# A change to a kernel

A Trainium2 kernel in raw Bass. Each change is traced through the code before it is run; then its result is given, and at the end why.

## The inputs

From the reference program:

~~~python
D_MODEL = 1024
BATCH = 1
SEQ = 512
DEPTH = 2
MIX_WIDTH = D_MODEL
HEAD_DIM = 64
N_HEADS_DIFF = MIX_WIDTH // (4 * HEAD_DIM)
N_HEADS_FOX = MIX_WIDTH // (2 * HEAD_DIM)
DIFF_WIDTH = N_HEADS_DIFF * 2 * HEAD_DIM
FOX_WIDTH = N_HEADS_FOX * HEAD_DIM
IN_WIDTH = 3 * DIFF_WIDTH + 3 * FOX_WIDTH + N_HEADS_FOX
ROT_DIM = HEAD_DIM // 4
ROPE_THETA = 500000.0
Q_BLOCK = 128
D_FF = ((8 * D_MODEL // 3 + 255) // 256) * 256
EPS = 1e-6
NEG_INF = -1e30
DEPTH_2 = 1
SB_HEADS = 8
SB_HEAD_DIM = 64
SB_WIDTH = SB_HEADS * SB_HEAD_DIM
HG_HEADS = 4
HG_KEY_DIM = 128
HG_VAL_DIM = 128
HG_KEY_WIDTH = HG_HEADS * HG_KEY_DIM
HG_WIDTH = HG_HEADS * HG_VAL_DIM
HG_CHUNK = 64
MIX_WIDTH_2 = SB_WIDTH + HG_WIDTH
FFN_HIDDEN = -(-8 * D_MODEL // (3 * 256)) * 256
IN_SIZES = (SB_WIDTH, SB_WIDTH, SB_WIDTH, HG_KEY_WIDTH, HG_KEY_WIDTH,
            HG_WIDTH, HG_WIDTH, D_MODEL, D_MODEL)
IN_WIDTH_2 = sum(IN_SIZES)
_drawn_inputs = setup_inputs
def setup_inputs(seed=0):
    out = dict(first_inputs(seed))
    for name, value in second_inputs(seed + 1).items():
        if name != "x":
            out[name + "_2"] = value
    return out
def setup_inputs(seed=0):
    import zlib
    import numpy as np
    out = dict(_drawn_inputs(seed))
    spreads = {}
    factors = {'norm1_g_2': 8.0,
     'q_norm_g_2': 26.425,
     'k_norm_g_2': 27.515,
     'lb_table_2': 8.0,
     'hg_norm_g_2': 8.0,
     'norm2_g_2': 7.617}
    for name, (base, spread) in spreads.items():
        noise = np.random.default_rng([zlib.crc32(name.encode()), seed]).standard_normal(out[name].shape)
        drawn = base * np.exp(spread * noise) if base else spread * noise
        out[name] = __import__('jax').numpy.asarray(drawn.astype(out[name].dtype))
    for name, factor in factors.items():
        out[name] = (out[name] * factor).astype(out[name].dtype)
    return out
~~~

## The kernel

This version passes the check below. Parts that the changes do not touch are left out, as marked.

~~~python
import math
from contextlib import ExitStack
import numpy as np
import concourse.bass as bass
from concourse import mybir
F32 = mybir.dt.float32
F32R = mybir.dt.float32r
BF16 = mybir.dt.bfloat16
I32 = mybir.dt.int32
ALU = mybir.AluOpType
ACT = mybir.ActivationFunctionType
AX = mybir.AxisListType
P = 128
SEQ = 512
D = 1024
DEPTH = 2
T = SEQ // P
KD = D // P
CW = 512
F = 2816
KF = F // P
HD = 64
NEG = -1.0e30
EPS = 1e-6
ROT = 8
THETA = 500000.0
LAM_INIT = [0.8 - 0.6 * math.exp(-0.3 * l) for l in range(DEPTH)]
R = 4
LEVELS = 7
EXP_TABLE = "natural_log_exp_and_others"
TWO_PI = []
# ... lines 32 to 39 left out
ROUND = 1.5 * 2 ** 23
# ... lines 41 to 59 left out
UPTO = 0
AFTER = LEVELS + 1
BEFORE = LEVELS + 2
ONES = LEVELS + 3
STAGES = []
# ... lines 65 to 67 left out
LAP0 = {}
_at = 0
for _name, _n in STAGES:
    LAP0[_name] = _at
    _at += _n
LAPS = dict(STAGES)
FFN_SEEN = {"ffn0": 0, "ffn1": 11, "ffn2": 22}
SETS = {"in": (3, 3), "out": (1, 1), "ffn": (0, 0), "down": (1, 1), "in2": (6, 5), "branch": (2, 2), "out2": (1, 0)}
# ... lines 76 to 81 left out
DOWN_SUBS = [2] * 7 + [1, 1] + [2] * 3
assert sum(DOWN_SUBS) == KF
def build(nc, x, positions, attn_pre_g, w_in, forget_bias, lam_q1, lam_k1, lam_q2, lam_k2, diff_sub_g,
# ... lines 85 to 88 left out
    with ctx:
        def sb(name, shape, dt=F32, scope=ctx):
            return scope.enter_context(nc.sbuf_tensor(name, shape, dt))
        def sem(name):
            return ctx.enter_context(nc.semaphore(name))
        X = sb("X", [P, T, D])
# ... lines 95 to 97 left out
        SUMS = sb("SUMS", [P, LEVELS + 4, P])
        PAIRS = sb("PAIRS", [P, LEVELS + 1, P], BF16)
        ident = sb("ident", [P, P])
        ident_b = sb("ident_b", [P, P], BF16)
        causal_b = sb("causal_b", [P, P], BF16)
        G = sb("G", [P, D])
# ... lines 104 to 109 left out
        small = sb("small", [P, 6, 32])
# ... lines 111 to 128 left out
        def at1(a, *dims):
            return view(R1, a, dims)
        def at2(a, *dims):
            return view(R2, a, dims)
        def view(tensor, a, dims):
            n = int(np.prod(dims))
            ap = tensor[:, a:a + n]
            if len(dims) == 2:
                return ap.rearrange("p (a b) -> p a b", b=dims[1])
            if len(dims) == 3:
                return ap.rearrange("p (a b c) -> p a b c", b=dims[1], c=dims[2])
            return ap
        XN = at2(0, T, D)
        QA = at2(0, T, CW)
        KA = at2(2048, T, CW)
        MIX = XN
        VA = at2(4096, T, 4, 129)
        QB = at2(6160, T, 8, 66)
        KB = at2(8272, T, 8, 66)
        VB = at2(10384, T, 8, 65)
        QAT = at2(12464, 4, SEQ)
        KAT = at2(14512, 4, SEQ)
# ... lines 151 to 154 left out
        SQ = at2(19888, T, CW)
        rot = at2(16560, 4, T, ROT * 8)
        QBT = at1(0, 8, SEQ)
        KBT = at1(4096, 8, SEQ)
# ... lines 159 to 162 left out
        QS, KS, VS = at2(0, T, CW), at2(2048, T, CW), at2(4096, T, CW)
        QH, KEY, LOGF, VAL, GG = (at2(6144 + 2048 * n, T, CW) for n in range(5))
        GATE_SB, GATE_HG = at2(16384, T, D), at2(20480, T, D)
        QST, KST, QHT, KHT = (at1(2048 * n, 4, SEQ) for n in range(4))
        sb_l = [at2(6144 + 512 * n, 1, SEQ)[:, 0, :] for n in range(3)] + [XN[:, n, CW:D] for n in range(3)]
        sb_sp = at2(7680, 2, 1280)
        NE = LEVELS + 2
# ... lines 170 to 182 left out
        causal_f = at2(12448, P)
        pairs_f = at2(12576, LEVELS + 1, P)
        lam_in = at2(13600, DEPTH * 4, HD)
        lam_s = at2(14112, 8)
        lam_t = at2(14120, DEPTH * 2, HD)
        PS = ctx.enter_context(nc.psum_tensor("PS", [P, 8, 512], F32))
        x_in = [sem(f"x_in{t}") for t in range(T)]
        const_in = sem("const_in")
        gain_in = sem("gain_in")
        raw_in = [sem(f"raw_in{r}") for r in range(R)]
        up_in = [sem(f"up_in{r}") for r in range(R)]
        hi_ready, lo_ready, w_used = sem("hi_ready"), sem("lo_ready"), sem("w_used")
        evac = [sem("evac0"), sem("evac1")]
        xn_ready, ts_mm, ts_hi, ts_lo = sem("xn_ready"), sem("ts_mm"), sem("ts_hi"), sem("ts_lo")
        x_ready, sq_done, ss_ready, y0_ready = sem("x_ready"), sem("sq_done"), sem("ss_ready"), sem("y0_ready")
        yg_done, tile_done, half_sq, base_ready, rstd_ready = (
            sem(n) for n in ("yg_done", "tile_done", "half_sq", "base_ready", "rstd_ready"))
        silu_done, h_mul, h_hi, h_lo = sem("silu_done"), sem("h_mul"), sem("h_hi"), sem("h_lo")
        trig_done, lam_dots, lam_exps = sem("trig_done"), sem("lam_dots"), sem("lam_exps")
        small_consts, fw_done, first_in, lb_in = sem("small_consts"), sem("fw_done"), sem("first_in"), sem("lb_in")
        dve_step, act_step, pool_step = sem("dve_step"), sem("act_step"), sem("pool_step")
        qk2_done = sem("qk2_done")
        f_mm, f_copied, f_turned, f_biased, f_log, f_gate, c_mm, c_placed = (sem(n) for n in ("f_mm", "f_copied", "f_turned", "f_biased", "f_log", "f_gate", "c_mm", "c_placed"))
        tr_mm, tr_act, tr_dve = sem("tr_mm"), sem("tr_act"), sem("tr_dve")
        s_mm, max_done, exp_done, pt_mm, pt_ev, o_mm, o_norm = (
            sem(n) for n in ("s_mm", "max_done", "exp_done", "pt_mm", "pt_ev", "o_mm", "o_norm"))
        out_done = sem("out_done")
        lb_max, lb_exp, lb_done = sem("lb_max"), sem("lb_exp"), sem("lb_done")
        sig_done, qk_copied, qk_sq, log_done, f_sum = (sem(n) for n in ("sig_done", "qk_copied", "qk_sq", "log_done", "f_sum"))
        z_mm, l_done, sp_done, rest_mm, arg_done, w_exp, w_mask, av_mm, av_ev = (
            sem(n) for n in ("z_mm", "l_done", "sp_done", "rest_mm", "arg_done", "w_exp", "w_mask", "av_mm", "av_ev"))
        e_mm, e_exp, qe_done, ke_done, a_mm, a_sum, ket_mm, ket_ev, kv_mm, state_done, oh_mm, oh_ev = (
# ... lines 215 to 219 left out
        TS_OF = {"in0": 0, "out0": 1, "ffn0": 2, "in1": 3, "out1": 4, "ffn1": 5, "in2": 6, "branch2": 7, "out2": 8, "ffn2": 9}
# ... lines 221 to 223 left out
            weights[f"out{l}"] = w_out[l]
            weights[f"ffn{l}"] = (w_gate[l], w_up[l])
            weights[f"down{l}"] = w_down[l]
        weights["in2"] = w_in_2[0]
        weights["branch2"] = w_branch_2[0]
        weights["out2"] = w_out_2[0]
        weights["ffn2"] = (w_ffn_gate_2[0], w_ffn_up_2[0])
        weights["down2"] = w_ffn_down_2[0]
        def is_down(stage):
            return stage.startswith("down")
        def first_set(stage):
            return 1 if is_down(stage) else 0
        def is_ffn(stage):
            return stage.startswith("ffn")
        TAIL = 1
        POOL_SCALES = 2
        TILED = ["out0", "down0", "out1", "down1", "out2", "down2"]
        def wait_tile(engine, stage, t):
            if t < T - 1:
                engine.wait_ge(tile_done, (T - 1) * TILED.index(stage) + t + 1)
            else:
                engine.wait_ge(w_used, 4 * (LAP0[stage] + LAPS[stage]))
        DIFF_SUMS, DIFF_ROOT = 43, 49
        def lap_subs(stage, lap3):
            return DOWN_SUBS[4 * lap3:4 * lap3 + 4] if is_down(stage) else [2] * 4
        items1 = []
        for h in range(4):
            cols = slice(h * P, (h + 1) * P)
            items1 += [(QA[:, :, cols], P, QAT[:, h, :], HD ** -0.5), (KA[:, :, cols], P, KAT[:, h, :], 1.0)]
        for h in range(8):
            items1 += [(QB[:, :, h, :], 66, QBT[0:66, h, :], HD ** -0.5), (KB[:, :, h, :], 66, KBT[0:66, h, :], 1.0)]
# ... lines 255 to 265 left out
        hg_units = [(i, h) for i in range(T) for h in range(4)]
# ... lines 267 to 271 left out
        def states_before(u):
            return min(u, 4 * (T - 1))
        block = ctx.enter_context(nc.Block())
        @block.sync
        def _(sp):
            for t in range(T):
                sp.dma_start(X[:, t, :], x[0, t * P:(t + 1) * P, :]).then_inc(x_in[t], 16)
            def load_lap(stage, lap, chunk, lap3):
                row = P * sum(sum(lap_subs(stage, before)) for before in range(lap3))
                for r, subs in enumerate(lap_subs(stage, lap3)):
                    rows = slice(row, row + subs * P)
                    row += subs * P
                    if lap is not None:
                        sp.wait_ge(lo_ready, 4 * (lap - 1) + r + 1)
                    if is_ffn(stage):
                        gate, up = weights[stage]
# ... lines 288 to 325 left out
                if is_down(stage):
                    with sp.Fori(0, 2) as chunk:
                        for lap3 in range(3):
                            load_lap(stage, LAP0[stage] + chunk * 3 + lap3, chunk, lap3)
                else:
                    with sp.Fori(first, laps) as chunk:
                        load_lap(stage, LAP0[stage] + chunk, chunk, 0)
            sp.wait_ge(final_ready, 1)
            sp.dma_start(out[0, :, 0:CW].rearrange("(t p) n -> p t n", p=P), X[:, :, 0:CW]).then_inc(out_done, 16)
            for t in range(T):
                sp.wait_ge(final_ready, t + 2)
                sp.dma_start(out[0, t * P:(t + 1) * P, CW:D], X[:, t, CW:D]).then_inc(out_done, 16)
            sp.wait_ge(out_done, 16 * (T + 1))
        @block.gpsimd
        def _(pool):
            def lo_lap(stage, lap, lap3, slots=range(R)):
                for r in slots:
                    subs = lap_subs(stage, lap3)[r]
                    pool.wait_ge(hi_ready, 4 * lap + r + 1)
                    nc.gpsimd.tensor_tensor(w_lo[:, r, 0:subs, :], raw[:, r, 0:subs, :],
                                            w_hi[:, r, 0:subs, :].bitcast(F32), ALU.subtract).then_inc(lo_ready, 1)
            norms = 0
            for stage, laps in STAGES:
                if is_down(stage):
                    with pool.Fori(0, 2) as chunk:
                        for lap3 in range(3):
                            lo_lap(stage, LAP0[stage] + chunk * 3 + lap3, lap3)
                elif stage[:-1] in ("in", "ffn") and stage != "in0":
                    lo_lap(stage, LAP0[stage], 0, range(TAIL))
                    for t in range(POOL_SCALES):
                        pool.wait_ge(rstd_ready, POOL_SCALES * norms + t + 1)
                        nc.gpsimd.tensor_scalar(XN[:, t, :], X[:, t, :], small[:, 5, t:t + 1], None,
                                                ALU.mult).then_inc(xn_ready, 1)
                    norms += 1
                    lo_lap(stage, LAP0[stage], 0, range(TAIL, R))
                    with pool.Fori(1, laps) as chunk:
                        lo_lap(stage, LAP0[stage] + chunk, 0)
                elif stage in ("out0", "out1"):
                    l = int(stage[-1])
                    lo_lap(stage, LAP0[stage], 0)
                    mixed = MIX[:, :, 0:CW]
                    pool.wait_ge(o_norm, len(units1) * l + 32)
                    nc.gpsimd.tensor_tensor(SQ, mixed, mixed, ALU.mult).then_inc(diff_sq, 1)
                    pool.wait_ge(diff_rstd, l + 1)
                    for t in range(T):
                        row = MIX[:, t, 0:CW].rearrange("p (h d) -> p h d", h=4)
                        nc.gpsimd.tensor_tensor(row, row, small[:, 5, 4 * t:4 * t + 4].unsqueeze(2).to_broadcast([P, 4, P]),
                                                ALU.mult).then_inc(xn_ready, 1)
                    lo_lap(stage, LAP0[stage] + 1, 0)
                elif stage != "branch2":
                    with pool.Fori(0, laps) as chunk:
                        lo_lap(stage, LAP0[stage] + chunk, 0)
                else:
                    lo_lap(stage, LAP0[stage], 0)
                    for u in range(len(units2)):
                        pool.wait_ge(w_exp, u + 1)
                        diag = sb_l[u % 6][:, 0:P]
                        nc.gpsimd.tensor_tensor(diag, diag, SUMS[:, BEFORE, :], ALU.mult).then_inc(w_mask, 1)
                    for u, (i, h) in enumerate(hg_units):
                        pool.wait_ge(e_exp, u + 1)
                        if u >= 2:
                            pool.wait_ge(oh_mm, u - 1)
                        nc.gpsimd.tensor_tensor(
                            hg_k[u % 2], hg_e[u % 2][:, 1:NE, :],
                            KHT[:, h, i * P:(i + 1) * P].unsqueeze(1).to_broadcast([P, LEVELS + 1, P]),
                            ALU.mult).then_inc(ke_done, 1)
                    lo_lap(stage, LAP0[stage] + 1, 0)
        @block.scalar
        def _(act):
            steps = [0]
            roots = [0]
            def link(ins):
                steps[0] += 1
                ins.then_inc(act_step, 1)
                act.wait_ge(act_step, steps[0])
            def hi_lap(stage, lap, lap3=0, ffn_lap=None, slots=range(R)):
                for r in slots:
                    subs = lap_subs(stage, lap3)[r]
                    act.wait_ge(raw_in[r], 16 * lap + 16)
                    if is_ffn(stage):
                        act.wait_ge(up_in[r], 16 * ffn_lap + 16)
                    if not (isinstance(lap, int) and lap == 0):
                        act.wait_ge(w_used, 4 * (lap - 1) + r + 1)
                    nc.scalar.activation(w_hi[:, r, 0:subs, :], raw[:, r, 0:subs, :], ACT.Copy).then_inc(hi_ready, 1)
            def hi_first(stage, slots=range(R)):
                hi_lap(stage, LAP0[stage], 0, FFN_SEEN.get(stage), slots)
            def transposed_hi(stage, late=R):
                ts = TS_OF[stage]
                for k in range(KD):
                    if k >= 4 and late + k - 4 < R:
                        hi_first(stage, [late + k - 4])
                    act.wait_ge(ts_mm, KD * ts + k + 1)
                    nc.scalar.activation(xt_hi[:, k, :], PS[:, 4 + k % 4, :], ACT.Copy,
                                         scale=gcol[:, ts, k:k + 1]).then_inc(ts_hi, 1)
            def first_root(n, count):
                link(nc.scalar.activation(small[:, 3, 0:n], small[:, 0, 0:n], ACT.Ln, scale=1.0 / count, bias=EPS))
                roots[0] += 1
                nc.scalar.activation(small[:, 1, 0:n], small[:, 3, 0:n], ACT.Exp, scale=-0.5).then_inc(y0_ready, 1)
            def norm_tile(n, t):
                if n == 0:
                    act.wait_ge(x_in[t], 16)
                else:
                    act.wait_ge(x_ready, 4 * (n - 1) + t + 1)
                nc.scalar.activation(XN[:, t, :], X[:, t, :], ACT.Square,
                                     accum_out=small[:, 0, t:t + 1]).then_inc(sq_done, 1)
                act.wait_ge(sq_done, 4 * n + t + 1)
                link(nc.scalar.activation(small[:, 3, t:t + 1], small[:, 0, t:t + 1], ACT.Ln, scale=1.0 / D, bias=EPS))
                nc.scalar.activation(small[:, 1, t:t + 1], small[:, 3, t:t + 1], ACT.Exp, scale=-0.5).then_inc(y0_ready, 1)
                roots[0] += 1
            def post_tile(stage, n_post, t, junk):
# ... lines 436 to 439 left out
                nc.scalar.activation(junk[:, t, :], PS[:, 4 * (1 - first) + t, :], ACT.Square,
                                     accum_out=ssq[:, 1, t:t + 1]).then_inc(half_sq, 1)
                if t == 0:
                    act.wait_ge(base_ready, n_post + 1)
                act.wait_ge(half_sq, 4 * n_post + t + 1)
                link(nc.scalar.activation(small[:, 3, t:t + 1], ssq[:, 1, t:t + 1], ACT.Ln, scale=1.0 / D,
                                          bias=vbase[:, t:t + 1]))
                nc.scalar.activation(small[:, 1, t:t + 1], small[:, 3, t:t + 1], ACT.Exp, scale=-0.5).then_inc(y0_ready, 1)
                roots[0] += 1
            def norm_follows(n, before):
                for t in range(T + 1):
                    if t < T:
                        before(t)
                    if t >= 1:
                        norm_tile(n, t - 1)
            for dst, src in ((ident[:, :], identity), (gcol[:, 0, :], attn_pre_g[0].rearrange("(k p) -> p k", p=P))):
                act.dma_start(dst, src, allow_slow_non_contiguous=True).then_inc(first_in, 16)
            act.preload_act_table_set(EXP_TABLE)
            for t in range(T):
                norm_tile(0, t)
            act.wait_ge(first_in, 32)
            hi_first("in0", range(1))
            transposed_hi("in0", 1)
            act.wait_ge(lam_dots, 1)
            nc.scalar.activation(lam_s[:, 4:8], lam_s[:, 0:4], ACT.Exp).then_inc(lam_exps, 1)
            act.preload_act_table(ACT.Sin)
            nc.scalar.activation(cs[:, :, :, :], ang[:, 4:6], ACT.Sin).then_inc(trig_done, 1)
            act.preload_act_table_set(EXP_TABLE)
            def attention1(l):
                stage = f"in{l}"
                with act.Fori(0, LAPS[stage] - 1) as i:
                    hi_lap(stage, LAP0[stage] + 1 + i)
                hi_first(f"out{l}")
                act.wait_ge(f_mm, l + 1)
                nc.scalar.activation(f_rows, PS[0:16, 0, :], ACT.Copy).then_inc(f_copied, 1)
                act.wait_ge(f_biased, l + 1)
                link(nc.scalar.activation(fy[:, 1], fy[:, 0], ACT.Abs))
                link(nc.scalar.activation(fy[:, 1], fy[:, 1], ACT.Exp, scale=-1.0))
                nc.scalar.activation(fy[:, 1], fy[:, 1], ACT.Ln, bias=1.0).then_inc(f_log, 1)
                for n, (src, rows, dst, scale) in enumerate(items1):
                    if n % 2 == 0:
                        act.wait_ge(tr_mm, len(items1) * l + n + 1)
                        nc.scalar.activation(dst, PS[0:rows, 2 + n % 6, :], ACT.Copy, scale=scale).then_inc(tr_act, 1)
                b = len(units1) * l
                for u in range(len(units1) + 3):
                    if u < len(units1):
                        i = units1[u][2]
                        act.wait_ge(max_done, b + u + 1)
                        if b + u >= 4:
                            act.wait_ge(pt_mm, b + u - 3)
                        nc.scalar.activation(prob[:, u % 4, 0:P * (i + 1)], PS[:, u % 4, 0:P * (i + 1)], ACT.Exp,
                                             bias=nmax[:, u % 4:u % 4 + 1]).then_inc(exp_done, 1)
                    if u == DIFF_ROOT:
                        act.wait_ge(ss_ready, l + 1)
                        first_root(16, 2 * HD)
                    v = u - 3
                    if v >= 0:
                        i = units1[v][2]
                        act.wait_ge(pt_mm, b + v + 1)
                        if b + v >= 2:
                            act.wait_ge(o_mm, b + v - 1)
                        nc.scalar.activation(probT[:, v % 2, 0:P * (i + 1)], PS[:, 4 + v % 2, 0:P * (i + 1)],
                                             ACT.Copy).then_inc(pt_ev, 1)
            def product_with_post(stage, n_post, next_stage, junk):
                laps, first = LAPS[stage] // 2, first_set(stage)
                for lap in range(1, laps + 1):
                    hi_lap(stage, LAP0[stage] + lap, lap % laps)
                act.wait_ge(yg_done, n_post + 1)
                for t in range(T):
                    last = nc.scalar.activation(junk[:, t, :], PS[:, 4 * first + t, :], ACT.Square,
# ... lines 510 to 520 left out
            def swiglu(stage, next_stage):
                seen = FFN_SEEN[stage]
                act.preload_act_table(ACT.Silu)
                def chunk_body(c, s, last):
                    if last:
                        hi_first(next_stage)
                    else:
                        hi_lap(stage, LAP0[stage] + c + 1, 0, seen + c + 1)
                    act.wait_ge(w_used, 4 * (LAP0[stage] + c) + 4)
                    if not (isinstance(c, int) and seen + c == 0):
                        act.wait_ge(h_mul, 2 * (seen + c))
                    nc.scalar.activation(silu_g[:, :, :], PS[:, 4 * s:4 * s + 2, :], ACT.Silu).then_inc(silu_done, 1)
                chunk_body(0, 0, False)
                chunk_body(1, 1, False)
                with act.Fori(1, 5) as i:
                    chunk_body(2 * i, 0, False)
                    chunk_body(2 * i + 1, 1, False)
                chunk_body(10, 0, True)
                act.preload_act_table_set(EXP_TABLE)
# ... lines 540 to 549 left out
            def in2_hi(c):
                if c + 1 < LAPS["in2"]:
                    hi_lap("in2", LAP0["in2"] + c + 1)
                else:
                    hi_first("branch2")
            def chunk_done(c):
                act.wait_ge(w_used, 4 * (LAP0["in2"] + c) + 4)
# ... lines 557 to 564 left out
            for c, dst in ((3, QH), (4, KEY), (6, GG)):
                in2_hi(c)
                chunk_done(c)
                ins = nc.scalar.activation(dst, PS[:, 4 * (c % 2):4 * (c % 2) + 4, :], ACT.Sigmoid)
                ins.then_inc(sig_done, 1)
                if c == 4:
                    in2_hi(5)
# ... lines 572 to 601 left out
            for u in range(len(hg_units) + 2):
# ... lines 603 to 615 left out
                if v >= 0:
                    i, h = hg_units[v]
                    act.wait_ge(oh_mm, v + 1)
                    nc.scalar.activation(SQ3[:, h, :], PS[:, 6, 0:P], ACT.Square, accum_out=small[:, 0, v:v + 1])
                    nc.scalar.activation(MIX[:, i, CW + h * P:CW + (h + 1) * P], PS[:, 6, 0:P], ACT.Copy).then_inc(oh_ev, 1)
                    if h == 3:
                        act.wait_ge(oh_ev, v + 1)
                        cols = slice(4 * i, 4 * i + 4)
                        link(nc.scalar.activation(small[:, 3, cols], small[:, 0, cols], ACT.Ln, scale=1.0 / P, bias=EPS))
                        nc.scalar.activation(small[:, 1, cols], small[:, 3, cols], ACT.Exp, scale=-0.5).then_inc(y0_ready, 1)
                        roots[0] += 1
            transposed_hi("branch2")
# ... lines 628 to 638 left out
        def _(dve):
            V = nc.vector
            steps = [0]
            roots = [0]
            def link(ins):
                steps[0] += 1
                ins.then_inc(dve_step, 1)
                dve.wait_ge(dve_step, steps[0])
            def refine(cols):
                y, v, a = small[:, 1, cols], small[:, 2, cols], small[:, 4, cols]
                roots[0] += 1
                dve.wait_ge(y0_ready, roots[0])
                link(V.tensor_tensor(a, y, y, ALU.mult))
                link(V.scalar_tensor_tensor(a, a, -0.5, v, ALU.mult, ALU.mult))
                return V.scalar_tensor_tensor(small[:, 5, cols], a, 1.5, y, ALU.add, ALU.mult)
            def root(n, count):
                link(V.tensor_scalar(small[:, 2, 0:n], small[:, 0, 0:n], 1.0 / count, EPS, ALU.mult, ALU.add))
                link(refine(slice(0, n)))
            def norm_tile(n, t):
                dve.wait_ge(sq_done, 4 * n + t + 1)
                link(V.tensor_scalar(small[:, 2, t:t + 1], small[:, 0, t:t + 1], 1.0 / D, EPS, ALU.mult, ALU.add))
                ins = refine(slice(t, t + 1))
                if 0 < n and t < POOL_SCALES:
                    ins.then_inc(rstd_ready, 1)
                else:
                    link(ins)
                    V.tensor_scalar(XN[:, t, :], X[:, t, :], small[:, 5, t:t + 1], None, ALU.mult).then_inc(xn_ready, 1)
            def norm_follows(n, before):
                for t in range(T + 1):
                    if t < T:
                        before(t)
                    if t >= 1:
                        norm_tile(n, t - 1)
            def transposed_lo(stage):
                ts = TS_OF[stage]
                for k in range(KD):
                    dve.wait_ge(ts_hi, KD * ts + k + 1)
                    V.scalar_tensor_tensor(xt_lo[:, k, :], PS[:, 4 + k % 4, :], gcol[:, ts, k:k + 1],
                                           xt_hi[:, k, :].bitcast(F32), ALU.mult, ALU.subtract).then_inc(ts_lo, 1)
            def chunk_done(stage, lap):
                dve.wait_ge(w_used, 4 * (LAP0[stage] + lap) + 4)
            def banks(s):
                return PS[:, 4 * s:4 * s + 4, :]
            def heads(ap, n):
                return ap.rearrange("p t (h d) -> p t h d", h=n)
# ... lines 684 to 722 left out
            def rotary(buf):
                b = heads(buf, 8)
                t1, t2 = b[:, :, :, 0:ROT], b[:, :, :, ROT:2 * ROT]
                cos, sin = (cs[:, n].unsqueeze(2).to_broadcast([P, T, 8, ROT]) for n in range(2))
                r = [rot[:, n].rearrange("p t (h d) -> p t h d", h=8) for n in range(4)]
                V.tensor_tensor(r[0], t1, cos, ALU.mult)
                V.tensor_tensor(r[1], t2, sin, ALU.mult)
                V.tensor_tensor(r[2], t2, cos, ALU.mult)
                link(V.tensor_tensor(r[3], t1, sin, ALU.mult))
                V.tensor_tensor(t1, r[0], r[1], ALU.subtract)
                link(V.tensor_tensor(t2, r[2], r[3], ALU.add))
            def attention1(l):
# ... lines 735 to 759 left out
                for n, (src, rows, to, scale) in enumerate(items1):
                    if n == 8:
                        dve.wait_ge(c_mm, l + 1)
                        c_sum = PS[:, 0, 0:T * 8].rearrange("p (t h) -> p t h", h=8)
                        V.tensor_scalar(QB[:, :, :, 64], c_sum, 8.0, None, ALU.mult)
                        V.tensor_scalar(KB[:, :, :, 65], c_sum, -1.0, None, ALU.mult).then_inc(c_placed, 1)
                    if n % 2:
                        dve.wait_ge(tr_mm, len(items1) * l + n + 1)
                        V.tensor_scalar(to, PS[0:rows, 2 + n % 6, :], scale, None, ALU.mult).then_inc(tr_dve, 1)
                b = len(units1) * l
                for u in range(len(units1) + 5):
# ... lines 771 to 776 left out
                    if v >= 0:
# ... lines 778 to 785 left out
                        elif m == 0:
                            link(V.reciprocal(r, o[:, P:P + 1]))
                            V.tensor_scalar(otmp[:, i % 2, :], o[:, 0:P], r, None, ALU.mult).then_inc(o_norm, 1)
                        else:
                            link(V.reciprocal(r, o[:, P:P + 1]))
# ... lines 791 to 793 left out
                    if 0 <= u - DIFF_SUMS < T:
# ... lines 795 to 799 left out
                        if t == T - 1:
                            ins.then_inc(ss_ready, 1)
                            dve.wait_ge(ss_ready, l + 1)
                            link(V.tensor_scalar(small[:, 2, 0:16], small[:, 0, 0:16], 1.0 / (2 * HD), EPS, ALU.mult, ALU.add))
# ... lines 804 to 828 left out
            def swiglu(stage):
                seen = FFN_SEEN[stage]
                def chunk_body(c, s):
                    dve.wait_ge(silu_done, seen + c + 1)
                    for j in range(2):
                        n = 2 * (seen + c) + j
                        if not (isinstance(n, int) and n == 0):
                            dve.wait_ge(h_lo, n)
                        V.tensor_tensor(h_tmp[:, :], silu_g[:, j, :], PS[:, 4 * s + 2 + j, :], ALU.mult).then_inc(h_mul, 1)
                        dve.wait_ge(h_mul, n + 1)
                        V.tensor_scalar(ht_hi[:, 2 * c + j, :], h_tmp[:, :], 1.0, None, ALU.mult).then_inc(h_hi, 1)
                        dve.wait_ge(h_hi, n + 1)
                        V.tensor_tensor(ht_lo[:, 2 * c + j, :], h_tmp[:, :], ht_hi[:, 2 * c + j, :].bitcast(F32),
                                        ALU.subtract).then_inc(h_lo, 1)
                chunk_body(0, 0)
                chunk_body(1, 1)
                with dve.Fori(1, 5) as i:
                    chunk_body(2 * i, 0)
                    chunk_body(2 * i + 1, 1)
                chunk_body(10, 0)
# ... lines 849 to 865 left out
            for c in range(7):
# ... lines 867 to 879 left out
                elif c in (2, 5):
                    chunk_done("in2", c)
                    V.tensor_copy((VS if c == 2 else VAL), banks(c % 2)).then_inc(evac[c % 2], 1)
                elif c in (3, 6):
                    buf = QH if c == 3 else GG
                    dve.wait_ge(sig_done, {3: 1, 6: 3}[c])
                    V.tensor_tensor(buf, buf, banks(c % 2), ALU.mult).then_inc(evac[c % 2], 1)
                else:
# ... lines 888 to 891 left out
                    link(V.tensor_scalar(KEY, LOGF, -1.0, 1.0, ALU.mult, ALU.add))
                    V.tensor_scalar(LOGF, LOGF, 2.0 ** -62, None, ALU.max).then_inc(f_sum, 1)
            V.memset(mark[:, 2:3], 1.0).then_inc(qk2_done, 1)
            for n, (src, rows, to, scale) in enumerate(items2):
                if n % 2:
                    dve.wait_ge(tr_mm, 2 * len(items1) + n + 1)
                    V.tensor_scalar(to, PS[:, n % 8, :], scale, None, ALU.mult).then_inc(tr_dve, 1)
            for u in range(len(units2) + 5):
                if u < len(units2):
# ... lines 901 to 922 left out
            for u in range(len(hg_units) + 3):
# ... lines 924 to 942 left out
                if 0 <= v < len(hg_units) and hg_units[v][0] < T - 1:
# ... lines 944 to 947 left out
                    if i == 0:
                        V.tensor_copy(st, PS[:, 7, 0:P]).then_inc(state_done, 1)
                    else:
                        V.scalar_tensor_tensor(st, st, dtot[:, v % 4:v % 4 + 1], PS[:, 7, 0:P], ALU.mult,
                                               ALU.add).then_inc(state_done, 1)
                v = u - 3
                if v >= 0 and hg_units[v][1] == 3:
                    i = hg_units[v][0]
                    cols = slice(4 * i, 4 * i + 4)
                    dve.wait_ge(oh_ev, v + 1)
                    link(V.tensor_scalar(small[:, 2, cols], small[:, 0, cols], 1.0 / P, EPS, ALU.mult, ALU.add))
                    link(refine(cols))
                    for h in range(4):
                        part = MIX[:, i, CW + h * P:CW + (h + 1) * P]
                        ins = V.scalar_tensor_tensor(part, part, small[:, 5, 4 * i + h:4 * i + h + 1],
                                                     GG[:, i, h * P:(h + 1) * P], ALU.mult, ALU.mult)
                    ins.then_inc(xn_ready, 1)
            transposed_lo("branch2")
            for q in range(4):
# ... lines 967 to 970 left out
                if q % 2:
                    dve.wait_ge(evac[1], SET0["branch2"][1] + q // 2 + 1)
                    for t in range(T):
                        ins = V.tensor_tensor(GATE_SB[:, t, cols], GATE_SB[:, t, cols], GATE_HG[:, t, cols], ALU.add)
                        if q == 3:
                            ins.then_inc(xn_ready, 1)
            transposed_lo("out2")
            chunk_done("out2", 0)
            V.tensor_tensor(X[:, :, 0:CW], X[:, :, 0:CW], banks(0), ALU.add).then_inc(evac[0], 1)
            def out2_tile(t):
                wait_tile(dve, "out2", t)
                V.tensor_tensor(X[:, t, CW:D], X[:, t, CW:D], PS[:, 4 + t, :], ALU.add).then_inc(x_ready, 1)
            norm_follows(5, out2_tile)
            transposed_lo("ffn2")
            swiglu("ffn2")
            chunk_done("down2", 2)
            V.tensor_tensor(X[:, :, 0:CW], X[:, :, 0:CW], banks(1), ALU.add).then_inc(final_ready, 1)
            for t in range(T):
                wait_tile(dve, "down2", t)
                V.tensor_tensor(X[:, t, CW:D], X[:, t, CW:D], PS[:, t, :], ALU.add).then_inc(final_ready, 1)
        @block.tensor
        def _(pe):
            mm = nc.tensor.matmul
            def three(out_, a_hi, a_lo, b_hi, b_lo, start, stop):
                mm(out_, a_hi, b_hi, start=start, stop=False)
                mm(out_, a_hi, b_lo, start=False, stop=False)
                return mm(out_, a_lo, b_hi, start=False, stop=stop)
            def transposed(stage, k):
                ts = TS_OF[stage]
                by_two = stage[:-1] in ("in", "ffn") and ts > 0
                if k >= 4:
                    pe.wait_ge(ts_lo, KD * ts + k - 3)
                for t in range(T):
                    if k == 0:
                        pe.wait_ge(xn_ready, T * ts + (T if by_two else t + 1))
                    last = nc.tensor.transpose(PS[:, 4 + k % 4, t * P:(t + 1) * P],
                                               SOURCE[stage][:, t, k * P:(k + 1) * P], ident[:, :])
                last.then_inc(ts_mm, 1)
            def transposed_start(stage):
                if SET0[stage][1]:
                    pe.wait_ge(evac[1], SET0[stage][1])
                for k in range(4):
                    transposed(stage, k)
            def transposed_next(stage, k):
                if k < 4:
                    transposed(stage, k + 4)
            SOURCE = {"in0": XN, "ffn0": XN, "in1": XN, "ffn1": XN, "in2": XN, "ffn2": XN,
                      "out0": MIX, "out1": MIX, "branch2": MIX, "out2": GATE_SB}
            def set_free(stage, c, s):
                n = SET0[stage][s] + c // 2 if isinstance(c, int) else SET0[stage][s] + c
                if not (isinstance(n, int) and n == 0):
                    pe.wait_ge(evac[s], n)
            def use_slot(r, sub, out_banks, a_hi, a_lo, start, stop):
                for t in range(T):
                    tok = slice(t * P, (t + 1) * P)
                    last = three(out_banks[:, t, :], a_hi[:, tok], a_lo[:, tok], w_hi[:, r, sub, :], w_lo[:, r, sub, :],
                                 start, stop)
                return last
            def token_chunk(stage, lap, s, laps, first, tiled=False):
                a_hi, a_lo = (ht_hi, ht_lo) if is_down(stage) else (xt_hi, xt_lo)
                kn = KF if is_down(stage) else KD
                tail = (laps - 1, TAIL) if tiled else (laps, 0)
                k = 0
                for lap3 in range(laps):
                    for r, subs in enumerate(lap_subs(stage, lap3)):
                        if (lap3, r) >= tail:
                            break
                        pe.wait_ge(lo_ready, 4 * (lap + lap3) + r + 1)
                        for sub in range(subs):
                            if first and not is_down(stage):
                                pe.wait_ge(ts_lo, KD * TS_OF[stage] + k + 1)
                            if first and is_down(stage) and k >= KF - 4:
                                pe.wait_ge(h_lo, KF * (TILED.index(stage) // 2) + k + 1)
# ... lines 1044 to 1053 left out
                for t in range(T):
                    tok = slice(t * P, (t + 1) * P)
                    k = k0
                    for r in range(tail[1], R):
                        if t == 0:
                            pe.wait_ge(lo_ready, 4 * (lap + laps - 1) + r + 1)
                        for sub in range(lap_subs(stage, laps - 1)[r]):
                            last = three(PS[:, 4 * s + t, :], a_hi[:, k, tok], a_lo[:, k, tok], w_hi[:, r, sub, :],
# ... lines 1062 to 1065 left out
                    if t < T - 1:
                        last.then_inc(tile_done, 1)
            def project(stage):
                n = LAPS[stage]
                for c in range(2):
                    set_free(stage, c, c)
                    token_chunk(stage, LAP0[stage] + c, c, 1, c == 0)
                with pe.Fori(1, n // 2) as i:
                    for s in range(2):
                        pe.wait_ge(evac[s], SET0[stage][s] + i)
                        token_chunk(stage, LAP0[stage] + 2 * i + s, s, 1, False)
                if n % 2:
                    set_free(stage, n - 1, 0)
                    token_chunk(stage, LAP0[stage] + n - 1, 0, 1, False)
            def two_chunks(stage):
                laps = LAPS[stage] // 2
                for c in range(2):
                    s = c ^ first_set(stage)
                    set_free(stage, c, s)
                    token_chunk(stage, LAP0[stage] + c * laps, s, laps, c == 0, c == 1)
            def swiglu(stage):
                seen = FFN_SEEN[stage]
                def chunk(c, s, first):
                    if not (isinstance(c, int) and c < 2):
                        pe.wait_ge(h_mul, 2 * (seen + c) - 2)
                    elif c == 0:
                        pe.wait_ge(evac[0], SET0[stage][0])
                    for r in range(R):
                        pe.wait_ge(lo_ready, 4 * (LAP0[stage] + c) + r + 1)
                        for sub in range(2):
                            k = 2 * r + sub
                            if first:
                                pe.wait_ge(ts_lo, KD * TS_OF[stage] + k + 1)
                            for j in range(4):
                                cols = slice(j * P, (j + 1) * P)
                                last = three(PS[:, 4 * s + j, :], w_hi[:, r, sub, cols], w_lo[:, r, sub, cols],
                                             xt_hi[:, k, :], xt_lo[:, k, :], k == 0, k == KD - 1)
                            if sub == 1:
                                last.then_inc(w_used, 1)
                            if first:
                                transposed_next(stage, k)
                chunk(0, 0, True)
                chunk(1, 1, False)
                with pe.Fori(1, 5) as i:
                    chunk(2 * i, 0, False)
                    chunk(2 * i + 1, 1, False)
                chunk(10, 0, False)
                pe.wait_ge(h_mul, 2 * (seen + 10))
            def transpose_item(n, base, items, bank, reuse):
                src, rows, _, _ = items[n]
                m = n - reuse
                if m >= 0:
                    done = base // 2 + m // 2 + 1
                    pe.wait_ge(tr_dve if m % 2 else tr_act, done)
                for t in range(T):
                    last = nc.tensor.transpose(PS[0:rows, bank, t * P:(t + 1) * P], src[:, t, :], ident[:, :])
                last.then_inc(tr_mm, 1)
# ... lines 1123 to 1238 left out
            for u in range(len(hg_units) + 2):
# ... lines 1240 to 1249 left out
                if 0 <= v < len(hg_units):
# ... lines 1251 to 1261 left out
                    if i < T - 1:
                        if v >= 1:
                            pe.wait_ge(ket_ev, v)
                        nc.tensor.transpose(PS[:, 5, 0:P], hg_k[v % 2][:, LEVELS, :], ident[:, :]).then_inc(ket_mm, 1)
                v = u - 2
                if v >= 0:
                    i, h = hg_units[v]
                    val = VAL[:, i, h * P:(h + 1) * P]
                    if i < T - 1:
                        pe.wait_ge(ket_ev, v + 1)
                        if v >= 1:
                            pe.wait_ge(state_done, v)
                        mm(PS[:, 7, 0:P], hg_ket[:, v % 2, :], val, start=True, stop=True).then_inc(kv_mm, 1)
                    pe.wait_ge(a_sum, v + 1)
                    if v >= 1:
                        pe.wait_ge(oh_ev, v)
                    last = mm(PS[:, 6, 0:P], hg_at[:, v % 2, :], val, start=True, stop=i == 0)
                    if i > 0:
                        pe.wait_ge(state_done, 4 * (i - 1) + h + 1)
                        last = mm(PS[:, 6, 0:P], hg_q[v % 2][:, UPTO, :], hg_state[:, h, :], start=False, stop=True)
                    last.then_inc(oh_mm, 1)
            transposed_start("branch2")
            for q in range(4):
                half = q % 2
                set_free("branch2", q, half)
                for r in (2 * half, 2 * half + 1):
                    pe.wait_ge(lo_ready, 4 * (LAP0["branch2"] + q // 2) + r + 1)
                    for sub in range(2):
                        k = 2 * r + sub
                        if q < 2:
                            pe.wait_ge(ts_lo, KD * TS_OF["branch2"] + (k if q == 0 else KD - 1) + 1)
                        last = use_slot(r, sub, PS[:, 4 * half:4 * half + 4, :], xt_hi[:, k, :], xt_lo[:, k, :],
                                        k % 4 == 0, k % 4 == 3)
                        if sub == 1:
                            last.then_inc(w_used, 1)
                        if q == 0:
                            transposed_next("branch2", k)
            transposed_start("out2")
            two_chunks("out2")
            transposed_start("ffn2")
            swiglu("ffn2")
            two_chunks("down2")
_INS = ["x", "positions", "attn_pre_g", "w_in", "forget_bias", "lam_q1", "lam_k1", "lam_q2", "lam_k2", "diff_sub_g",
        "w_out", "attn_post_g", "ffn_pre_g", "w_gate", "w_up", "w_down", "ffn_post_g", "norm1_g_2", "w_in_2",
        "q_norm_g_2", "k_norm_g_2", "lb_table_2", "hg_norm_g_2", "w_branch_2", "w_out_2", "norm2_g_2",
        "w_ffn_gate_2", "w_ffn_up_2", "w_ffn_down_2"]
def kernel(**inputs):
    import concourse.bacc as bacc
    from concourse.bass_utils import run_bass_kernel_spmd
    nc = bacc.Bacc("TRN2", target_bir_lowering=False, num_devices=1)
    arrays, args = {}, []
    for name in _INS:
        arrays[f"in_{name}"] = np.ascontiguousarray(inputs[name])
    for name, table in shape_constants().items():
        arrays[f"in_{name}"] = np.ascontiguousarray(table)
    for name, a in arrays.items():
        args.append(nc.dram_tensor(name, a.shape, mybir.dt.from_np(a.dtype), kind="ExternalInput").ap())
    args.append(nc.dram_tensor("out_0", (1, SEQ, D), F32, kind="ExternalOutput").ap())
# ... lines 1320 to 1323 left out
~~~

## The check

Each version is built for the chip and then run in the instruction-level simulator with its race detector on. The run must end, and the outputs must be finite and agree with the reference within bounds. A version can fail by a data race, a semaphore race, a deadlock, NaN or inf, wrong values, a read of memory that it has not written, or a refusal by the build. The simulator fills memory that was never written with NaN and refuses most reads of bytes that still belong to an earlier tile.

## Change 1, to the kernel above

~~~diff
--- before.py
+++ after.py
@@ -195,8 +195,8 @@
         evac = [sem("evac0"), sem("evac1")]
         xn_ready, ts_mm, ts_hi, ts_lo = sem("xn_ready"), sem("ts_mm"), sem("ts_hi"), sem("ts_lo")
         x_ready, sq_done, ss_ready, y0_ready = sem("x_ready"), sem("sq_done"), sem("ss_ready"), sem("y0_ready")
-        yg_done, tile_done, half_sq, base_ready, rstd_ready = (
-            sem(n) for n in ("yg_done", "tile_done", "half_sq", "base_ready", "rstd_ready"))
+        yg_done, tile_done, half_sq, base_ready = (
+            sem(n) for n in ("yg_done", "tile_done", "half_sq", "base_ready"))
         silu_done, h_mul, h_hi, h_lo = sem("silu_done"), sem("h_mul"), sem("h_hi"), sem("h_lo")
         trig_done, lam_dots, lam_exps = sem("trig_done"), sem("lam_dots"), sem("lam_exps")
         small_consts, fw_done, first_in, lb_in = sem("small_consts"), sem("fw_done"), sem("first_in"), sem("lb_in")
@@ -236,7 +236,6 @@
         def is_ffn(stage):
             return stage.startswith("ffn")
         TAIL = 1
-        POOL_SCALES = 2
         TILED = ["out0", "down0", "out1", "down1", "out2", "down2"]
         def wait_tile(engine, stage, t):
             if t < T - 1:
@@ -338,28 +337,16 @@
             sp.wait_ge(out_done, 16 * (T + 1))
         @block.gpsimd
         def _(pool):
-            def lo_lap(stage, lap, lap3, slots=range(R)):
-                for r in slots:
-                    subs = lap_subs(stage, lap3)[r]
+            def lo_lap(stage, lap, lap3):
+                for r, subs in enumerate(lap_subs(stage, lap3)):
                     pool.wait_ge(hi_ready, 4 * lap + r + 1)
                     nc.gpsimd.tensor_tensor(w_lo[:, r, 0:subs, :], raw[:, r, 0:subs, :],
                                             w_hi[:, r, 0:subs, :].bitcast(F32), ALU.subtract).then_inc(lo_ready, 1)
-            norms = 0
             for stage, laps in STAGES:
                 if is_down(stage):
                     with pool.Fori(0, 2) as chunk:
                         for lap3 in range(3):
                             lo_lap(stage, LAP0[stage] + chunk * 3 + lap3, lap3)
-                elif stage[:-1] in ("in", "ffn") and stage != "in0":
-                    lo_lap(stage, LAP0[stage], 0, range(TAIL))
-                    for t in range(POOL_SCALES):
-                        pool.wait_ge(rstd_ready, POOL_SCALES * norms + t + 1)
-                        nc.gpsimd.tensor_scalar(XN[:, t, :], X[:, t, :], small[:, 5, t:t + 1], None,
-                                                ALU.mult).then_inc(xn_ready, 1)
-                    norms += 1
-                    lo_lap(stage, LAP0[stage], 0, range(TAIL, R))
-                    with pool.Fori(1, laps) as chunk:
-                        lo_lap(stage, LAP0[stage] + chunk, 0)
                 elif stage in ("out0", "out1"):
                     l = int(stage[-1])
                     lo_lap(stage, LAP0[stage], 0)
@@ -460,6 +447,7 @@
             act.wait_ge(first_in, 32)
             hi_first("in0", range(1))
             transposed_hi("in0", 1)
+            hi_lap("in0", 1)
             act.wait_ge(lam_dots, 1)
             nc.scalar.activation(lam_s[:, 4:8], lam_s[:, 0:4], ACT.Exp).then_inc(lam_exps, 1)
             act.preload_act_table(ACT.Sin)
@@ -467,8 +455,8 @@
             act.preload_act_table_set(EXP_TABLE)
             def attention1(l):
                 stage = f"in{l}"
-                with act.Fori(0, LAPS[stage] - 1) as i:
-                    hi_lap(stage, LAP0[stage] + 1 + i)
+                with act.Fori(2 if l == 0 else 1, LAPS[stage]) as lap:
+                    hi_lap(stage, LAP0[stage] + lap)
                 hi_first(f"out{l}")
                 act.wait_ge(f_mm, l + 1)
                 nc.scalar.activation(f_rows, PS[0:16, 0, :], ACT.Copy).then_inc(f_copied, 1)
@@ -657,12 +645,8 @@
             def norm_tile(n, t):
                 dve.wait_ge(sq_done, 4 * n + t + 1)
                 link(V.tensor_scalar(small[:, 2, t:t + 1], small[:, 0, t:t + 1], 1.0 / D, EPS, ALU.mult, ALU.add))
-                ins = refine(slice(t, t + 1))
-                if 0 < n and t < POOL_SCALES:
-                    ins.then_inc(rstd_ready, 1)
-                else:
-                    link(ins)
-                    V.tensor_scalar(XN[:, t, :], X[:, t, :], small[:, 5, t:t + 1], None, ALU.mult).then_inc(xn_ready, 1)
+                link(refine(slice(t, t + 1)))
+                V.tensor_scalar(XN[:, t, :], X[:, t, :], small[:, 5, t:t + 1], None, ALU.mult).then_inc(xn_ready, 1)
             def norm_follows(n, before):
                 for t in range(T + 1):
                     if t < T:
@@ -995,25 +979,23 @@
                 mm(out_, a_hi, b_hi, start=start, stop=False)
                 mm(out_, a_hi, b_lo, start=False, stop=False)
                 return mm(out_, a_lo, b_hi, start=False, stop=stop)
-            def transposed(stage, k):
-                ts = TS_OF[stage]
-                by_two = stage[:-1] in ("in", "ffn") and ts > 0
-                if k >= 4:
-                    pe.wait_ge(ts_lo, KD * ts + k - 3)
-                for t in range(T):
-                    if k == 0:
-                        pe.wait_ge(xn_ready, T * ts + (T if by_two else t + 1))
-                    last = nc.tensor.transpose(PS[:, 4 + k % 4, t * P:(t + 1) * P],
-                                               SOURCE[stage][:, t, k * P:(k + 1) * P], ident[:, :])
-                last.then_inc(ts_mm, 1)
+            def turn(stage, k, t):
+                ins = nc.tensor.transpose(PS[:, 4 + k % 4, t * P:(t + 1) * P],
+                                          SOURCE[stage][:, t, k * P:(k + 1) * P], ident[:, :])
+                if t == T - 1:
+                    ins.then_inc(ts_mm, 1)
             def transposed_start(stage):
                 if SET0[stage][1]:
                     pe.wait_ge(evac[1], SET0[stage][1])
-                for k in range(4):
-                    transposed(stage, k)
+                for t in range(T):
+                    pe.wait_ge(xn_ready, T * TS_OF[stage] + t + 1)
+                    for k in range(4):
+                        turn(stage, k, t)
             def transposed_next(stage, k):
                 if k < 4:
-                    transposed(stage, k + 4)
+                    pe.wait_ge(ts_lo, KD * TS_OF[stage] + k + 1)
+                    for t in range(T):
+                        turn(stage, k + 4, t)
             SOURCE = {"in0": XN, "ffn0": XN, "in1": XN, "ffn1": XN, "in2": XN, "ffn2": XN,
                       "out0": MIX, "out1": MIX, "branch2": MIX, "out2": GATE_SB}
             def set_free(stage, c, s):
~~~

### Trace

1. The hunks in order.
   - Semaphores: `rstd_ready` goes.
   - `POOL_SCALES` goes.
   - GpSimd: `lo_lap` loses `slots`, and the in/ffn branch that scaled XN tiles 0 and 1 goes.
   - ScalarE: `hi_lap("in0", 1)` is added before the `lam_dots` wait.
   - `attention1` on ScalarE: Fori bounds become 2 or 1 up to LAPS.
   - VectorE `norm_tile`: scales all four XN tiles and raises `xn_ready` itself.
   - TensorE: `transposed` becomes `turn`. `transposed_start` loops t outside k, over PSUM banks 4 to 7, waiting on `xn_ready` per tile.

2. Are removed names still used? The printed `lo_lap` calls all pass three arguments. No printed line left uses `rstd_ready` or `POOL_SCALES`. `TAIL` stays for `token_chunk`. This closes on the printed lines.

3. GpSimd coverage. Stages in1, ffn0, ffn1, in2 and ffn2 now fall into `elif stage != "branch2"`, which runs `lo_lap(LAP0+chunk)` for chunk 0 to laps-1. Before, lap 0 was split into slot 0 and slots 1 to 3, then laps 1 onwards. `lo_ready` still gets four increments a lap, in the same order.

4. ScalarE laps. For l=0 the old loop did laps 1 to LAPS-1. The new code does lap 1 early and 2 to LAPS-1 in the loop. For l=1 it does LAP0+1 to LAP0+LAPS-1, as before. Every lap is covered once.

5. Can the early lap 1 deadlock? `hi_lap("in0", 1)` waits for `raw_in[r]` 32 and `w_used` r+1.
   - `w_used` 1 to 4 come from TensorE chunk 0, which needs `lo_ready` 1 to 4 and `ts_lo` 1 to 8.
   - `transposed_hi("in0", 1)` has already issued lap 0 slots 1 to 3 (at k=4, 5, 6) and all eight `ts_hi`.
   - VectorE must run `transposed_lo("in0")` before it could wait on `lam_exps` or `trig_done`: ScalarE's own k=4 step needs `ts_mm` 5, hence `ts_lo` 1.
   - SP's lap 1 load is gated in print by `lo_ready` r+1.
   No printed cycle exists; part of `load_lap` is left out.

6. VectorE `norm_tile`, n=1, t=0. It waits `sq_done` 5, links the refinement, then writes XN tile 0 from X. ScalarE's Square into the same XN tile raised that `sq_done`, so the two writes are ordered. `link` waits for `small[:, 5, t]` before it is read as a scalar pointer. `xn_ready` now rises in tile order from one engine, so value T*ts+t+1 means tiles 0 to t.

7. `transposed_next`: the old wait for column k+4 was `KD*ts + (k+4) - 3`, and the new one is `KD*ts + k + 1`. They are equal. `ts_mm` also keeps its order: at t=3 the increments come for k=0, 1, 2, 3, each after that bank's earlier three transposes.

8. Do the non-norm stages have their sources ready for t=0, k=1 to 3?
   - out0/out1: GpSimd's increment t covers MIX[:, t, 0:CW], which is k 0 to 3.
   - out2: columns 0:CW were added at q=1, before q=3 raises `xn_ready`.
   - branch2: the first increment follows VectorE's wait on `oh_ev`, which comes after the first mixer's units in program order. The printed lines leave the exact writer of columns 0:CW out.

9. What did the removed `by_two` wait also protect? For in/ffn with ts>0, the old k=0 wait was `T*ts + T` before any transpose. The new first wait is `T*ts + 1`, followed at once by transposes into all of banks 4, 5, 6, 7, columns 0:128. Does anything still read those banks then? The remaining guard is `evac[1]` at `SET0[stage][1]`.

10. After down stages: `first_set` is 1, so the first chunk uses banks 4 to 7 and the second, per-tile one uses banks 0 to 3. SETS gives `"down": (1, 1)`. The per-tile reads miss the transposes' banks, so in1 and in2 hold. For out0/out1 the second chunk is in banks 4 to 7 and SETS counts one `evac[1]`; where it is raised lies in left-out lines.

11. ffn2 after out2. `first_set("out2")` is 0, so chunk c=1 lands in banks 4 to 7. SETS has `"out2": (1, 0)`: no `evac[1]` is counted for that chunk. The printed VectorE code agrees: `banks(0)` raises `evac[0]`, while `out2_tile` does `V.tensor_tensor(X[:, t, CW:D], X[:, t, CW:D], PS[:, 4 + t, :], ALU.add).then_inc(x_ready, 1)`. With SET0 as a running total over stages (its lines are left out), `SET0["ffn2"][1]` is already met by branch2's evacuations, before out2's second chunk.

12. VectorE's order in `norm_follows(5, out2_tile)`:
    - t=0: `out2_tile(0)` reads bank 4.
    - t=1: `out2_tile(1)` reads bank 5, then `norm_tile(5, 0)` raises `xn_ready` to 4*9+1 = 37.
    - t=2: `out2_tile(2)` reads bank 6, then `norm_tile(5, 1)` raises 38.
    - t=3: `out2_tile(3)` reads bank 7, then `norm_tile(5, 2)`.
    - t=4: `norm_tile(5, 3)` raises 40.

13. TensorE in `transposed_start("ffn2")`: it passes `xn_ready` 37 and writes bank 4, 5, 6, 7 columns 0:128 for t=0. `out2_tile(2)` is issued only after the increment to 37, and no later TensorE wait stands before the k=2 write to bank 6. So that read and that write are unordered. Bank 7 is worse: `out2_tile(3)` follows `norm_tile(5, 1)` with its chain of links and the ScalarE root, so the transpose can overwrite columns 0:128 of the residual product first. In the old code, 40 came after all four tile reads, which closed exactly this.

14. The Trainium skill's PSUM page states that TensorE writing and VectorE reading the same bank and quadrant without a guard is a collision that the hardware does not arbitrate. It is also an overlap of bytes here: `PS[:, 4 + t, :]` covers columns 0:128.

15. Weighing. Counts, laps and the early `hi_lap` hold in print. The per-tile `xn_ready` wait dropped the only order between ffn2's transposes and the reads of banks 6 and 7 from out2. That pair is unordered on every schedule, so the race detector should meet it before any wrong value is compared. The forecast is a data race on PSUM.

Verdict before the run: it fails with a data race (chance of passing: 5 in 100).

### Result

The version failed with a data race.

~~~text
PsumBankConflict: PSUM bank conflict (core 0): Activation READ(PS) and the earlier PE WRITE(PS) both use PSUM bank 6, partitions 0-31, and nothing orders them: the earlier instruction is PE instruction #7615 and engine Activation is only synchronized with PE instructions through #7604.
Prior Instruction I-13921 :  PE Matmult out=[dt.float32@PS_set+3328:[[4096, 128], [1, 128]]] in=[dt.float32@ident_set:[[128, 128], [1, 128]], dt.float32@R2_set+2304:[[24576, 128], [1, 128]]] start_tensor_calc=True stop_tensor_calc=True is_transpose=True tile_size=(128, 128) tile_position=(0, 0) 
Current Instruction I-3910 : ACT Activation wait:S[oh_mm]>=16 out=[dt.float32@R1_set+3200:[[8192, 128], [1, 128]], dt.float32@small_set+15:[[192, 128], [1, 1]]] in=[dt.float32@PS_set+3072:[[4096, 128], [1, 128]], 0, 1, 0] func=ActivationFunctionType.Square 
~~~

## Trying a fix

The PE write is the branch2 transpose t=2, k=2: PS+3328 is bank 6, column 256, and R2+2304 is MIX tile 2, column 256. The Activation, `oh_mm`>=16, squares `PS[:, 6, 0:P]` for the last unit. `xn_ready` 31 needs only `oh_ev` 12, so it does not cover that read; 32 follows `oh_ev` 16. The old k=0 pass took all four counts before any write to bank 6, while the change's t-outer loop writes banks 4 to 7 from the first count. The repair must restore the full count before those banks are touched. ffn2 has the same slip (step 13): 37 precedes the `out2_tile` reads of banks 6 and 7. One wait expression serves both stages; the others keep the per-tile order.

~~~diff
--- before.py
+++ after.py
@@ -989,5 +989,6 @@
                     pe.wait_ge(evac[1], SET0[stage][1])
                 for t in range(T):
-                    pe.wait_ge(xn_ready, T * TS_OF[stage] + t + 1)
+                    whole = stage in ("branch2", "ffn2")
+                    pe.wait_ge(xn_ready, T * TS_OF[stage] + (T if whole else t + 1))
                     for k in range(4):
                         turn(stage, k, t)
~~~

Counts 32 and 40 follow `oh_ev` 16 and all four `out2_tile` reads, so both bank conflicts close. Neither count needs a later TensorE instruction, so no deadlock arises. The earlier norm stages evidently ran before the reported conflict without one. In out2 the `evac[1]` wait likely covers branch2's last reads of banks 4 to 7. The remaining risk is a left-out reader in out2 or a hidden later fault, which weighs little. Chance of passing: 90 in 100.

The patched version passed the check.

The pass confirms that the branch2 conflict is gone; the patched version was not run on a chip. The patch cures the fault: 32 follows `oh_ev` 16. It gives up the per-tile start in branch2, even bank 4's earlier one, and in ffn2, where the kernel before the change also waited for 40. No run tested the ffn2 half alone. The try's "must restore the full count" is too strong: for the reported pair a TensorE wait for `oh_ev` 16 before the first write to bank 6 would do, and bank 4 need not wait for it. The try's out2 guard was a guess at left-out lines.

## Why change 1 failed

The deciding rule, in the message and on the PSUM page of the Trainium skill, is that two engines on one bank and quadrant need ordering. Before the change, `transposed` took all four waits at k=0, on bank 4 alone, and so protected the later banks. A chip can raise `PSUM_COLLISION` and read wrong data; the t=0 transpose also overwrites the very columns being read.

The trace in hindsight. The forecast was right about the failure, though by another pair than the reported one. Steps 9 and 13 decided it: spreading the `xn_ready` waits over t lets later banks be written early. Step 9 confined that mechanism to "in/ffn with ts>0", and step 8 tested branch2 only for its sources, never for bank 6's reader.

Step 15 is false in "the race detector should meet it": the run stopped earlier, at branch2.

Step 13's ffn2 race stands by the code and was not reported by a run. The patched version excludes it by waiting for `xn_ready` 40. Steps 5, 8, 10 and 11 rested partly on left-out lines.

To carry over. When a loop interchange spreads per-tile waits across PSUM banks, list for every call site the last access by another engine to each bank and check that the waits before the first new write to that bank cover it, not only that the source tile is ready.
